# A change to a kernel

A Trainium2 kernel in Tile. Each change is traced through the code before it is run; then its result is given, and at the end why.

## The inputs

From the reference program:

~~~python
D_MODEL = 1024
BATCH = 1
SEQ = 512
DEPTH = 2
GRID_W = 64
CTX_LEN = 256
HEAD_DIM = 64
N_HEADS = D_MODEL // HEAD_DIM
HEADS_A = N_HEADS // 2
HEADS_B = N_HEADS - HEADS_A
GQA_GROUP = 4
KV_A = HEADS_A // GQA_GROUP
KV_B = HEADS_B // GQA_GROUP
WINDOW = 128
Q_BLOCK = 128
HEADS_C = D_MODEL // (2 * HEAD_DIM)
FFN_HIDDEN = ((8 * D_MODEL // 3 + 255) // 256) * 256
ROPE_THETA = 10000.0
EPS = 1e-6
NEG_INF = -1e30
N_EVEN = (DEPTH + 1) // 2
N_ODD = DEPTH // 2
EVEN_IN = (HEADS_A + 2 * KV_A + HEADS_B + 2 * KV_B) * HEAD_DIM
EVEN_OUT = (HEADS_A + HEADS_B) * HEAD_DIM
ODD_IN = 3 * 2 * HEADS_C * HEAD_DIM
ODD_OUT = HEADS_C * 2 * HEAD_DIM
kernel_name = "hybrid_dit_window_axial_diff_prefix"
_drawn_inputs = setup_inputs
def setup_inputs(seed: int = 0) -> dict:
    key = jax.random.key(seed)
    ks = jax.random.split(key, 26)
    f32 = jnp.float32
    def nrm(k, shape, s):
        return jax.random.normal(k, shape, f32) * s
    def gain(k, shape):
        return 1.0 + 0.02 * jax.random.normal(k, shape, f32)
    D, F, d = D_MODEL, FFN_HIDDEN, HEAD_DIM
    return {
        "x": nrm(ks[0], (BATCH, SEQ, D), 1.0),
        "c": nrm(ks[1], (BATCH, D), 1.0),
        "ctx": nrm(ks[2], (BATCH, CTX_LEN, D), 1.0),
        "c_ctx": nrm(ks[3], (D,), 1.0),
        "mod_w": nrm(ks[4], (DEPTH, D, 6 * D), 0.5 * D ** -0.5),
        "mod_b": nrm(ks[5], (DEPTH, 6 * D), 0.02),
        "norm_mix_w": gain(ks[6], (DEPTH, D)),
        "norm_ffn_w": gain(ks[7], (DEPTH, D)),
        "ev_w_in": nrm(ks[8], (N_EVEN, D, EVEN_IN), D ** -0.5),
        "ev_w_out": nrm(ks[9], (N_EVEN, EVEN_OUT, D), EVEN_OUT ** -0.5),
        "ev_qn_a": gain(ks[10], (N_EVEN, d)),
        "ev_kn_a": gain(ks[11], (N_EVEN, d)),
        "ev_qn_b": gain(ks[12], (N_EVEN, d)),
        "ev_kn_b": gain(ks[13], (N_EVEN, d)),
        "ev_sink_a": nrm(ks[14], (N_EVEN, HEADS_A), 0.5),
        "od_w_in": nrm(ks[15], (N_ODD, D, ODD_IN), D ** -0.5),
        "od_w_out": nrm(ks[16], (N_ODD, ODD_OUT, D), ODD_OUT ** -0.5),
        "od_qn": gain(ks[17], (N_ODD, d)),
        "od_kn": gain(ks[18], (N_ODD, d)),
        "od_lq1": nrm(ks[19], (N_ODD, d), 0.1),
        "od_lk1": nrm(ks[20], (N_ODD, d), 0.1),
        "od_lq2": nrm(ks[21], (N_ODD, d), 0.1),
        "od_lk2": nrm(ks[22], (N_ODD, d), 0.1),
        "od_subln": gain(ks[23], (N_ODD, 2 * d)),
        "ffn_w_in": nrm(ks[24], (DEPTH, D, 2 * F), D ** -0.5),
        "ffn_w_out": nrm(ks[25], (DEPTH, F, D), F ** -0.5),
    }
def setup_inputs(seed=0):
    import zlib
    import numpy as np
    out = dict(_drawn_inputs(seed))
    spreads = {}
    factors = {'norm_mix_w': 8.0,
     'norm_ffn_w': 6.625,
     'ev_qn_a': 8.0,
     'ev_kn_a': 8.0,
     'ev_qn_b': 8.0,
     'ev_kn_b': 8.0,
     'ev_sink_a': 8.0,
     'od_qn': 8.0,
     'od_kn': 8.0,
     'od_lq1': 8.0,
     'od_lk1': 8.0,
     'od_lq2': 37.516,
     'od_lk2': 8.0,
     'od_subln': 197.35}
    for name, (base, spread) in spreads.items():
        noise = np.random.default_rng([zlib.crc32(name.encode()), seed]).standard_normal(out[name].shape)
        drawn = base * np.exp(spread * noise) if base else spread * noise
        out[name] = __import__('jax').numpy.asarray(drawn.astype(out[name].dtype))
    for name, factor in factors.items():
        out[name] = (out[name] * factor).astype(out[name].dtype)
    return out
~~~

## The kernel

This version passes the check below. Parts that the changes do not touch are left out, as marked.

~~~python
import math
from contextlib import ExitStack, contextmanager
import numpy as np
import concourse.bass as bass
import concourse.tile as tile
from concourse import mybir
from concourse._compat import with_exitstack
F32 = mybir.dt.float32
F32R = mybir.dt.float32r
BF16 = mybir.dt.bfloat16
AF = mybir.ActivationFunctionType
ALU = mybir.AluOpType
AX = mybir.AxisListType
AP = bass.AP
P = 128
D = 1024
KT = D // P
SEQ = 512
CTX = 256
NT = (SEQ + CTX) // P
NTX = SEQ // P
TOK = SEQ + CTX
HD = 64
FFN = 2816
NF = FFN // P
EPS = 1e-6
NEG = -1e30
GRID_W = 64
THETA = 10000.0
CTX_FIRST = (4, 5, 0, 1, 2, 3)
WBUF = 5
PBUF = 4
MODS0 = (0, 2, 2, 0)
LAM_INIT = 0.8 - 0.6 * math.exp(-0.3)
C_ID, C_S2, C_ONE, C_S4 = 0, 128, 130, 258
C_N = C_S4 + 4
def swap_pairs(ap):
    dims = [list(d) for d in ap.ap]
    step, n = dims[-1]
    return AP(ap.tensor, ap.offset + step, dims[:-1] + [[2 * step, n // 2], [-step, 2]])
def bc(ap, pos, n):
    dims = [list(d) for d in ap.ap]
    return AP(ap.tensor, ap.offset, dims[:pos] + [[0, n]] + dims[pos:])
def dram_rows(ap, n=P):
    return AP(ap.tensor, ap.offset, [[0, n]] + [list(d) for d in ap.ap])
@with_exitstack
def backbone(es: ExitStack, tc: tile.TileContext, x, c, ctx, c_ctx, mod_w, mod_b, norm_mix_w, norm_ffn_w,
# ... lines 48 to 51 left out
    PSUM = bass.MemoryType.PSUM
    cp = es.enter_context(tc.tile_pool(name="cp", bufs=1))
    keep = es.enter_context(tc.tile_pool(name="keep", bufs=1))
    small = es.enter_context(tc.tile_pool(name="small", bufs=6))
    dram = es.enter_context(tc.tile_pool(name="dram", bufs=1, space=bass.MemoryType.DRAM))
    p_1 = es.enter_context(tc.tile_pool(name="p_1", bufs=1, space=PSUM))
    p_sc = None
    turn = {"acc": 0, "tr": 0, "sum": 0}
    def phase_pool(name, side="left", **kw):
        return tc.tile_pool(name=name, bufs=1, side=side, reuse_waits="tile", **kw)
    class Pool:
        def __init__(self, name, side="left", **kw):
            self.cm = phase_pool(name, side, **kw)
            self.pool = self.cm.__enter__()
        def close(self):
            self.cm.__exit__(None, None, None)
    def raw_tile(shape, name):
        return keep.tile(shape, F32, name=name, tag="raw", bufs=2)
    def acc_tile(name, n=512, one=None):
        if one is None:
            one = turn["acc"] = 1 - turn["acc"]
        return p_1.tile([P, 512], F32, name=name, tag=f"acc{one}")[:, :n]
    def z_tile(name, shape):
        return acc_tile(name).rearrange("p (k c) -> p k c", c=P)
    def tr_tile(name, shape, dt=F32, one=None):
        if one is None:
            one = turn["tr"] = 1 - turn["tr"]
        return p_1.tile(shape, dt, name=name, tag=f"tr{one}")
    @contextmanager
    def behind(*names):
        with ExitStack() as st:
            for name in names:
                if name in turn:
                    st.enter_context(tc.issue_after(turn[name].ins))
            yield
    def f32(ap):
        return ap.bitcast(F32)
    cst = cp.tile([P, C_N], F32, name="cst")
    nc.sync.dma_start(cst, consts)
    start = Pool("start")
    rows = start.pool.tile([48, P], F32, name="rows")
# ... lines 93 to 96 left out
    brows = start.pool.tile([96, P], F32, name="brows")
    nc.scalar.dma_start(brows, mod_b.rearrange("l (k p) -> (l k) p", p=P))
    ident = cst[:, C_ID:C_ID + P]
    identr = cp.tile([P, P], F32R, name="identr")
    nc.scalar.copy(identr, ident)
    identb = cp.tile([P, P], BF16, name="identb")
    nc.scalar.copy(identb, ident)
    maskb = cp.tile([P, 2, P], BF16, name="maskb")
    mk = start.pool.tile([P, 2, P], F32, name="mk")
    nc.scalar.dma_start(mk, masks)
    nc.scalar.copy(maskb, mk)
    neghalf = cp.tile([P, 8], F32, name="neghalf")
# ... lines 109 to 112 left out
    cols = cp.tile([P, 48], F32, name="cols")
# ... lines 114 to 116 left out
    bcol = cp.tile([P, 2, 6, KT], F32, name="bcol")
    nc.vector.tensor_copy(bcol.rearrange("p l j k -> p (l j k)"), pb)
    s_pad = cp.tile([P, KT, 32], F32, name="s_pad")
# ... lines 120 to 122 left out
    def rsqrt(ss, n, inv, tag):
        r = small.tile([P, n], F32, name="rs_" + tag, tag="rs_" + tag)
        nc.gpsimd.tensor_scalar(r, ss, inv, EPS, ALU.mult, ALU.add)
        nc.gpsimd.tensor_tensor(r, r, neghalf[:, :n], ALU.pow)
        return r
    modc = [cp.tile([P, 6, KT, 2], F32, name=f"modc{l}") for l in range(2)]
    aff = [cp.tile([P, 2, KT, 2], F32, name=f"aff{l}") for l in range(2)]
    def mod_chunk(l, part, n, new_tile, pool, bank, wide=None, room=("modr", 1)):
        width, pieces = 256, 2
        c0 = part * D + n * width
        ps = p_1.tile([P, width], F32, name="mod", tag=bank) if wide is None else \
            wide.pool.tile([P, 1024], F32, name="mod", tag="sc", bufs=2)[:, :width]
        kp = KT // pieces
        for pc in range(pieces):
            w = new_tile([P, kp, width], "modw")
            nc.sync.dma_start(
                w, mod_w[l, pc * kp * P:(pc + 1) * kp * P, c0:c0 + width].rearrange("(j p) n -> p j n", p=P))
            for a in range(kp):
                k = pc * kp + a
                j = k % 4
                nc.tensor.matmul(ps[32 * j:32 * j + 32, :], s_pad[:, k, :], w[:, a, :],
                                 start=k < 4, stop=k >= 4, tile_position=(0, 32 * j))
        r = pool.tile([P, width], F32, name="modr", tag=room[0], bufs=room[1])
        nc.scalar.copy(r, ps)
        nb = width // P
        k0, k1 = n * nb, (n + 1) * nb
        pc2 = p_1.tile([P, nb, 2], F32, name="modcol", tag=bank)
        for b in range(nb):
            nc.tensor.matmul(pc2[:, b, :], r[:, b * P:(b + 1) * P], sel2, start=True, stop=True)
        add_mod(l, part, k0, k1, pc2, 2)
    def mods_by_pool(chunks, pool, bank=None):
        width = 256
        def bank_tile(name, shape):
            return tr_tile(name, shape) if bank is None else p_1.tile(shape, F32, name=name, tag=bank)
        all_accs = []
        for l, part, n, streams in chunks:
            c0 = part * D + n * width
            accs = [pool.tile([P, width], F32, name="ma", tag="ma", bufs=4) for _ in range(streams)]
            for pc in range(2):
                w = pool.tile([P, 4, width], F32, name="modw", tag="mw", bufs=2)
                nc.sync.dma_start(
                    w, mod_w[l, pc * 4 * P:(pc + 1) * 4 * P, c0:c0 + width].rearrange("(j p) n -> p j n", p=P))
                for i, acc in reversed(list(enumerate(accs))):
                    pr = pool.tile([P, 4, width], F32, name="modp", tag="mp", bufs=1) if i else w
                    for k in range(4):
                        kk = 8 * i + 4 * pc + k
                        nc.scalar.activation(pr[:, k], w[:, k], AF.Copy, scale=cols[:, kk:kk + 1])
                    nc.gpsimd.tensor_add(pr[:, 0:2], pr[:, 0:2], pr[:, 2:4])
                    if pc == 0:
                        nc.gpsimd.tensor_add(acc, pr[:, 0], pr[:, 1])
                    else:
                        nc.gpsimd.tensor_add(pr[:, 0], pr[:, 0], pr[:, 1])
                        nc.gpsimd.tensor_add(acc, acc, pr[:, 0])
            all_accs.extend(accs)
        def finish():
            ps = bank_tile("modrow", [P, width])
            for j, acc in enumerate(all_accs):
                nc.tensor.matmul(ps[32 * j:32 * j + 32, :], cst[:, C_ONE:C_ONE + 32], acc, start=True, stop=True,
                                 tile_position=(0, 32 * j))
            m = len(all_accs)
            r = all_accs[0]
            nc.scalar.copy(r[:32 * m], ps[:32 * m])
            ps = bank_tile("modcol", [P, 2, m])
            for b in range(2):
                nc.tensor.matmul(ps[:, b, :], r[:32 * m, b * P:(b + 1) * P], cst[:32 * m, C_S4:C_S4 + m],
                                 start=True, stop=True)
            i = 0
            for l, part, n, streams in chunks:
                add_mod(l, part, 2 * n, 2 * n + 2, ps[:, :, i:i + streams], streams)
                i += streams
        return finish
    def add_mod(l, part, k0, k1, ps, streams):
        mc = modc[l][:, part, k0:k1, 0:streams]
        nc.vector.tensor_tensor(mc, ps, bc(bcol[:, l, part, k0:k1], 2, streams), ALU.add)
        if part in (1, 4):
            f = 0 if part == 1 else 1
            w0 = 16 + 16 * f + 8 * l
            nc.vector.scalar_tensor_tensor(aff[l][:, f, k0:k1, 0:streams], mc, 1.0,
                                           bc(cols[:, w0 + k0:w0 + k1], 2, streams), ALU.add, ALU.mult)
    gmem = {}
    def gate_mem(l, part, i, bank=None):
        ps = tr_tile("gps", [KT, P]) if bank is None else p_1.tile([KT, P], F32, name="gps", tag=bank)
        nc.tensor.transpose(ps, modc[l][:, part, :, i], ident)
        row = small.tile([KT, P], F32, name="grow", tag="grow", bufs=2)
        nc.vector.tensor_copy(row, ps)
        mem = gmem[l, part, i] = dram.tile([KT, P], F32, name="gmem", tag=f"gmem{l}{part}{i}")
        nc.sync.dma_start(mem, row)
    def gate_row(l, part, i, pool):
        if (l, part, i) not in gmem:
            gate_mem(l, part, i)
        g = pool.tile([P, D], F32, name=f"g{i}", tag=f"g{i}")
        with tc.issue_after(turn["load"].ins):
            nc.sync.dma_start(g, dram_rows(gmem[l, part, i].rearrange("k p -> (k p)")))
        return g
    hT = [[keep.tile([P, KT, SEQ], F32R, name=f"hT{j}", tag=f"hT{j}"), None] for j in range(2)]
    def ctx_room(shape, dtype, name):
        return [keep.tile(shape, dtype, name=f"{name}{j}", tag=f"hTc{j}") for j in range(2)]
    def open_ctx():
        for j, new in enumerate(ctx_room([P, KT, TOK - SEQ], F32R, "hTc")):
            hT[j][1] = new
    open_ctx()
    def cols_T(j, s0, s1):
        return hT[j][0][:, :, s0:s1] if s1 <= SEQ else hT[j][1][:, :, s0 - SEQ:s1 - SEQ]
    def tile_T(j, t):
        return cols_T(j, t * P, (t + 1) * P)
    def norm_steps(t, xt, l, f, pool, tags=(("nh", 2), ("nhc", 2)), room=None, bank=tr_tile, to=None):
        i = 0 if t < NTX else 1
        h, hc = room or (pool.tile([P, KT, P], F32, name=name, tag=tag, bufs=n)
                         for name, (tag, n) in zip(("nh", "nhc"), tags))
        halves = hc if isinstance(hc, list) else [hc[:, 0:4], hc[:, 4:8]]
        ss = small.tile([P, 1], F32, name="nss", tag="nss")
# ... lines 234 to 236 left out
        turn[f"scaled{t}"] = nc.scalar.activation(h, xt, AF.Copy, scale=r)
        yield
        for g in range(2):
            pt = bank("npt", [P, 4, P])
            for k in range(4):
                turn["npt"] = nc.tensor.transpose(pt[:, k, :], h[:, 4 * g + k, :], ident)
# ... lines 243 to 252 left out
            (nc.gpsimd if g else nc.vector).tensor_sub(lo, halves[g], f32(hi))
    def norm_hT(*args, **kw):
        with tc.high_priority(300):
            for _ in norm_steps(*args, **kw):
                pass
    def unit(pool, views, shape, bufs, name, sub=None, new_tile=raw_tile):
        raw = new_tile(shape, name + "r")
        for dst, src in views(raw):
            turn["load"] = nc.sync.dma_start(dst, src)
        p_hi, p_lo = pool if isinstance(pool, tuple) else (pool, pool)
        hi = p_hi.tile(shape, F32R, name=name + "h", tag="whi", bufs=bufs)
        lo = p_lo.tile(shape, F32R, name=name + "l", tag="wlo", bufs=bufs)
        nc.scalar.copy(hi, raw)
        (sub or nc.vector).tensor_sub(lo, raw, f32(hi))
        return hi, lo
    def load_x(t, back=False):
        xt = keep.tile([P, D], F32, name=f"x{t}", tag="xo", bufs=6)
        src, t0 = (out if back else x, t) if t < NTX else (ctx, t - NTX)
        nc.sync.dma_start(xt, src[0, t0 * P:(t0 + 1) * P, :])
        return xt
    def rope_tables(pool, wq, wk):
        rp = raw_tile([P, NTX, 2, HD], "rp")
        nc.sync.dma_start(rp, rope)
        w = pool.tile([P, 2, HD], F32, name="rw", tag="rw")
# ... lines 277 to 279 left out
        tb = pool.tile([P, 2, NTX, 2, HD], F32, name="rt", tag="rt")
# ... lines 281 to 287 left out
    def head_tables(pool, wq, wk, nq, nk):
# ... lines 289 to 291 left out
        w = pool.tile([P, 2, 2, HD], F32, name="rw", tag="rw")
# ... lines 293 to 297 left out
        tb = pool.tile([P, NTX, 2, n, HD], F32, name="rt", tag="rt")
        wc = pool.tile([P, n, HD], F32, name="rc", tag="rc")
# ... lines 300 to 305 left out
    def rotate_all(raw, h0, n, t, wc, tb, pool):
        sq = pool.tile([P, n * HD], F32, name="sq", tag="qz", bufs=2)
        nc.scalar.activation(sq, raw, AF.Square)
        ss = small.tile([P, n], F32, name="qss", tag="qss")
        nc.vector.tensor_reduce(ss, sq.rearrange("p (h d) -> p h d", d=HD), AX.X, ALU.add)
        r = rsqrt(ss, n, 1.0 / HD, "q")
        y = pool.tile([P, n, HD], F32, name="qy", tag="qy", bufs=2)
# ... lines 313 to 316 left out
        z = pool.tile([P, n, HD], F32, name="qz", tag="qz", bufs=2)
# ... lines 318 to 322 left out
    def rotate(raw, nq, nk, t, w, tb, pool):
        n = nq + nk
        sq = pool.tile([P, n * HD], F32, name="sq", tag="qz", bufs=2)
        nc.scalar.activation(sq, raw, AF.Square)
        ss = small.tile([P, n], F32, name="qss", tag="qss")
        nc.vector.tensor_reduce(ss, sq.rearrange("p (h d) -> p h d", d=HD), AX.X, ALU.add)
        r = rsqrt(ss, n, 1.0 / HD, "q")
        y = pool.tile([P, n, HD], F32, name="qy", tag="qy", bufs=2)
        rh = raw.rearrange("p (h d) -> p h d", d=HD)
        parts = [p for p in ((0, 0, nq), (1, nq, nk)) if p[2]]
# ... lines 333 to 336 left out
        z = pool.tile([P, n, HD], F32, name="qz", tag="qz", bufs=2)
# ... lines 338 to 344 left out
    def project(ps, t, ws, c0, c1, ks=range(KT)):
        hs = [tile_T(j, t) for j in range(2)]
        for k in ks:
            whi, wlo = ws[k // 2]
            a, b = whi[:, k % 2, c0:c1], wlo[:, k % 2, c0:c1]
            nc.tensor.matmul(ps, hs[0][:, k, :], a, start=k == 0, stop=False)
            nc.tensor.matmul(ps, hs[0][:, k, :], b, start=False, stop=False)
            nc.tensor.matmul(ps, hs[1][:, k, :], a, start=False, stop=k == KT - 1)
    def residual(xt, ps, g, n, pool=None, eng=nc.vector, rb=2):
        tmp = ps if pool is None else pool.tile([P, 512], F32, name="rtmp", tag="rtmp", bufs=rb)
        nc.vector.tensor_mul(tmp, ps, g[:, n * 512:(n + 1) * 512])
        eng.tensor_add(xt[:, n * 512:(n + 1) * 512], xt[:, n * 512:(n + 1) * 512], tmp)
    def split(pool, src, shape, tag, bufs):
        hi = pool.tile(shape, F32R, name=tag + "h", tag=tag + "h", bufs=bufs)
        lo = pool.tile(shape, F32R, name=tag + "l", tag=tag + "l", bufs=bufs)
        turn[tag] = nc.scalar.copy(hi, src), nc.vector.tensor_sub(lo, src, f32(hi))
        return hi, lo
    def weights0(b, wp, sub, new_tile=raw_tile):
        qc, kc, vc = ((b * 256, 512 + 64 * b, 640 + 64 * b) if b < 2 else
                      (768 + (b - 2) * 256, 1280 + 64 * (b - 2), 1408 + 64 * (b - 2)))
        ws = []
        for u in range(4):
            def views(raw, u=u):
                for c0, c1, s in ((0, 256, qc), (256, 320, kc), (320, 384, vc)):
                    yield raw[:, :, c0:c1], ev_w_in[0, u * 256:(u + 1) * 256, s:s + c1 - c0].rearrange(
                        "(j p) n -> p j n", p=P)
            ws.append(unit(wp, views, [P, 2, 384], WBUF, "wi", sub, new_tile))
        return ws
    def tables0(j, tabs, wp):
        tabs[j] = rope_tables(wp, *((ev_qn_a[0], ev_kn_a[0]) if j == 0 else (ev_qn_b[0], ev_kn_b[0])))
    def in_proj0(b, ws, tabs, wp, st, qp):
        wc, tb = tabs[b // 2]
        kT = st.tile([P, 2, TOK], F32R, name="kT", tag="kT")
        vv = st.tile([P, NT, HD], F32, name="vv", tag="vv")
# ... lines 379 to 381 left out
        for t in CTX_FIRST:
            ps = acc_tile("inps", 384, one=0) if b else p_sc.pool.tile([P, 1024], F32, name="inps", tag="sc", bufs=2)[:, :384]
# ... lines 384 to 386 left out
            raw = wp.tile([P, 384], F32, name="qkv", tag="qkv", bufs=2)
# ... lines 388 to 391 left out
            qd = wp.tile([P, 4, 2, HD], F32R, name="qd", tag="qd", bufs=2)
            nc.scalar.copy(qd[:, :, 0, :], y[:, 0:4])
            nc.vector.tensor_sub(qd[:, :, 1, :], y[:, 0:4], f32(qd[:, :, 0, :]))
            kd = wp.tile([P, 2, 2, HD], F32R, name="kd", tag="kd", bufs=2)
# ... lines 396 to 400 left out
            def late(t=t, qd=qd, kd=kd):
                pt = tr_tile("qpt", [P, 4, P], F32R)
                for h in range(4):
                    nc.tensor.transpose(pt[:, h, :], qd[:, h].rearrange("p a d -> p (a d)"), identr)
                qt = qp.tile([P, 4, P], F32R, name="qt", tag="qt", bufs=6)
                nc.scalar.copy(qt, f32(pt))
                qs[t] = qt
                pk = tr_tile("kpt", [P, 2, P], F32R)
                for j in range(2):
                    nc.tensor.transpose(pk[:, j, :], kd[:, j].rearrange("p a d -> p (a d)"), identr)
                nc.scalar.copy(kT[:, :, t * P:(t + 1) * P], f32(pk))
# ... lines 412 to 414 left out
    def attend0(b, t, state, o_t, sink, negsink, mp):
# ... lines 416 to 432 left out
        P4 = mp.tile([P, 4, TOK], F32, name="Pt", tag="Pt", bufs=2)
        Pt = [P4[:, h, :] for h in range(4)]
        for hp in range(2):
            nm = small.tile([P, 2], F32, name="nm", tag="nm")
            sm = small.tile([P, 2], F32, name="sm", tag="sm")
            hs = 4 * b + 2 * hp
            for hh in range(2):
                sc = p_sc.pool.tile([P, 1024], F32, name="sc", tag="sc", bufs=2)
# ... lines 441 to 450 left out
                if isA:
                    mx = small.tile([P, 1], F32, name="mx", tag="mx")
# ... lines 453 to 458 left out
            if isA:
                es_ = small.tile([P, 2], F32, name="es", tag="es")
# ... lines 461 to 463 left out
            rc = small.tile([P, 2], F32, name="rc", tag="rc")
# ... lines 465 to 486 left out
    def neg_lambda(mp):
        lqk = mp.tile([HD, 4], F32, name="lqk")
        for j, a in enumerate((od_lq1, od_lk1, od_lq2, od_lk2)):
            nc.sync.dma_start(lqk[:, j:j + 1], a.rearrange("o d -> d o"))
        lpr = mp.tile([HD, 2], F32, name="lpr")
# ... lines 492 to 495 left out
        lex = mp.tile([P, 2], F32, name="lex")
        nc.scalar.activation(lex, lps, AF.Exp)
        nlam = mp.tile([P, 1], F32, name="nlam")
# ... lines 499 to 501 left out
    def in_proj1(h, tabs, wp, st, wh, qp, late):
# ... lines 503 to 505 left out
            def views(raw, u=u):
                for j in range(3):
                    yield raw[:, :, j * P:(j + 1) * P], od_w_in[
                        0, u * 256:(u + 1) * 256, j * D + h * P:j * D + (h + 1) * P].rearrange(
                        "(j p) n -> p j n", p=P)
            ws.append(unit(wh, views, [P, 2, 384], WBUF, "wi", nc.gpsimd if h or u % 2 else nc.vector))
        kT = st.tile([P, 2, TOK], F32R, name="kT", tag="kT")
        vv = st.tile([P, NT, P], F32, name="vv", tag="vv")
# ... lines 514 to 516 left out
        if h == 0:
            for t in (4, 0):
                two = p_sc.pool.tile([P, 2, 512], F32, name="inps", tag="sc", bufs=2)
# ... lines 520 to 526 left out
        for t in CTX_FIRST:
# ... lines 528 to 535 left out
            raw = wp.tile([P, 384], F32, name="qkv", tag="qkv", bufs=4)
# ... lines 537 to 541 left out
            if nq:
                qd = wp.tile([P, 2, 2, 2, HD], F32R, name="qd", tag="qd", bufs=3)
# ... lines 544 to 546 left out
            kd = wp.tile([P, 2, 2, HD], F32R, name="kd", tag="kd", bufs=3)
# ... lines 548 to 551 left out
            def transposes(t=t, nq=nq, qd=qd if nq else None, kd=kd):
                if nq:
# ... lines 554 to 557 left out
                    qt = qp.tile([P, 2, 2, P], F32R, name="qt", tag="qt", bufs=5)
# ... lines 559 to 568 left out
    def attend1(h, t, state, o_t, nlam, subln, mp):
        qs, kT, vv = state
        mx = small.tile([P, 2], F32, name="mx", tag="mx")
        sm = small.tile([P, 2], F32, name="sm", tag="sm")
        E = []
        for a in range(2):
            sc = p_sc.pool.tile([P, 1024], F32, name="sc", tag="sc", bufs=2)
# ... lines 576 to 581 left out
            e = mp.tile([P, TOK], F32, name="e", tag="e", bufs=PBUF)
            nc.scalar.activation(e, s, AF.Exp, bias=mx[:, a:a + 1], accum_out=sm[:, a:a + 1])
            E.append(e)
        rc = small.tile([P, 2], F32, name="rc", tag="rc")
        nc.vector.reciprocal(rc, sm)
        rt = small.tile([P, 1], F32, name="rt", tag="rt")
# ... lines 588 to 592 left out
        for g0, m in ((0, 4), (4, 2)):
# ... lines 594 to 596 left out
            PT = mp.tile([P, 4, P], F32, name="PT", tag="PT", bufs=3)
# ... lines 598 to 606 left out
        ss = small.tile([P, 1], F32, name="oss", tag="oss")
        o1 = mp.tile([P, P], F32, name="o1", tag="o1", bufs=2)
# ... lines 609 to 611 left out
    def out_units(wp, w_out, subs=(nc.gpsimd,), rooms=(raw_tile,)):
        ws = []
        for k in range(KT):
            def views(raw, k=k):
                yield raw, w_out[0, k * P:(k + 1) * P, :]
            ws.append(unit(wp, views, [P, D], 8, "wo", subs[k % len(subs)], rooms[k % len(rooms)]))
        return ws
    class OutProj:
        def __init__(self, l, ws, o_t, xs, pool):
            self.l, self.ws, self.o_t, self.xs, self.g = l, ws, o_t, xs, {}
            for i in range(2 if l == 0 else 1):
                self.g[i] = gate_row(l, 2, i, pool)
        def operand(self, t):
# ... lines 625 to 631 left out
            for q in range(2):
# ... lines 633 to 637 left out
                nc.vector.tensor_sub(olo[:, 4 * q:4 * q + 4], pt, f32(ohi[:, 4 * q:4 * q + 4]))
        def sums(self, t, bank=None, pool=None, add=nc.vector):
            ohi, olo = tile_T(0, t), tile_T(1, t)
            for n in range(2):
                ps = acc_tile("ops", one=bank)
                for k in range(KT):
                    a, b = (z[:, n * 512:(n + 1) * 512] for z in self.ws[k])
                    nc.tensor.matmul(ps, ohi[:, k, :], a, start=k == 0, stop=False)
                    nc.tensor.matmul(ps, ohi[:, k, :], b, start=False, stop=False)
                    nc.tensor.matmul(ps, olo[:, k, :], a, start=False, stop=k == KT - 1)
                residual(self.xs[t], ps, self.g[0 if t < NTX else 1], n, pool, add, 1)
    PRODUCTS = {"P1": ("G1", "B11", 0), "P2": ("G2", "B21", 2), "P3": ("S4", "B22", 1), "P4": ("U2", "T4", 0),
                "P5": ("S1", "T1", 1), "P6": ("S2", "T2", 0), "P7": ("S3", "T3", 0)}
    QUARTERS = ("G1", "U1", "G2", "U2")
    def block_order(first_half, second_half, hooks=None):
        order = [(0, w + "1") for w in QUARTERS] + [first_half, (1, "P1"), (1, "P2")]
        order += [(0, w + "2") for w in QUARTERS] + [second_half] + [(1, p) for p in ("P5", "P6", "P3", "P7")]
        for f in range(2, NF):
            order += [(f, "P1"), (f, "P5"), (f - 1, "P4")] + [(f, p) for p in ("P6", "P2", "P7", "P3")]
            order += (hooks or {}).get(f, [])
        return order + [(NF - 1, "P4")]
    def raw_quarters():
        wide = []
        def first_raw(name):
            i = QUARTERS.index(name) % 2
            if not i:
                wide.append(raw_tile([P, 2, 4, P], "wr"))
            return wide[-1][:, i]
        return first_raw
    def gate_up_blocks(l, N, H, order, first_raw, next_raw, ring, ahead, early, tmp, deep, hid, singles, z, after, done=None):
        raw, sums, ops, psum, tmps = {}, {}, {}, {}, {}
        def uses(f, p):
            return p[:2] if p in plain else PRODUCTS[p][0]
        plain = [w + th for w in QUARTERS for th in "12"]
        steps = [s for s in order if not callable(s)]
        last = {(f, uses(f, p)): i for i, (f, p) in enumerate(steps)}
        need = list(dict.fromkeys((f, uses(f, p)) for f, p in steps))
        loaded = 0
        def load(f):
            nonlocal loaded
            while loaded <= min(f, NF - 1):
                for name in QUARTERS:
                    c0 = loaded * P + (FFN if name[0] == "U" else 0)
                    u = int(name[1]) - 1
                    w = raw[loaded, name] = (first_raw if loaded == 0 else next_raw)(name)
                    turn["load"] = nc.sync.dma_start(
                        w, ffn_w_in[l, u * 512:(u + 1) * 512, c0:c0 + P].rearrange("(j p) n -> p j n", p=P))
                loaded += 1
# ... lines 686 to 701 left out
        def operand(n):
            source(n + 1)
            if n < len(need):
                w = raw[need[n]]
                hi, lo = early[n] if n < len(early) else (
                    ring.tile([P, 4, P], F32R, name=name, tag=name, bufs=ahead) for name in ("wbh", "wbl"))
# ... lines 708 to 715 left out
        def bank(f, i):
            if (f, i) not in psum:
                b = i if isinstance(i, int) else i[0]
                psum[f, i] = z("pz") if b == 2 else singles.pool.tile([P, 512], F32, name=f"p{b}", tag=f"p{b}", bufs=2)
            return psum[f, i]
        def product(f, p):
# ... lines 722 to 734 left out
            def copied(tag):
                c = tmps[f, tag] = tmp.tile([P, N], F32, name=tag, tag=tag, bufs=deep)
                nc.scalar.copy(c, ps)
            def small_tile():
                return tmp.tile([P, N], F32, name="c2", tag="c2", bufs=1)
            def gates():
                if (f, "cg") not in tmps:
                    tmps[f, "cg"] = tmp.tile([P, 2 * N], F32, name="cg", tag="cg", bufs=deep)
                return tmps[f, "cg"]
# ... lines 744 to 786 left out
    def split_into(to, src):
        hi, lo = to
        nc.scalar.copy(hi, src)
        nc.vector.tensor_sub(lo, src, f32(hi))
    def way_out0(xs, hidm, pool, places_w, places_h, hooks, done):
        held = 2
        g = [gate_row(0, 5, i, pool) for i in range(2)]
        for p, tiles in enumerate(((4, 5, 0), (1, 2, 3))):
            banks = [singles.pool.tile([P, 512], F32, name="dps", tag=tag, bufs=2) for tag in ("p0", "p0", "p1", "p1")]
            banks += [p_1.tile([P, 512], F32, name="dps", tag=tag) for tag in (("tr0", "tr1"), ("acc0", "acc1"))[p]]
            places = [(t, n) for t in tiles for n in range(2)]
            ready = {}
            raws = raw_tile([P, len(places_w), 3, P], "hr") if not p else None
            def ready_hid(f):
                def views(raw):
                    yield raw, ffn_w_out[0, f * P:(f + 1) * P, :]
                early = not p and f < len(places_w)
                raw = raws[:, f] if early else pool.tile([P, 3, P], F32, name="hr", tag="hr", bufs=3)
                for a, b, t in ((0, 2, 4), (2, 3, 0)) if not p else ((0, 3, 1),):
                    nc.sync.dma_start(raw[:, a:b], hidm[f][:, t * P:(t + b - a) * P].rearrange("p (t c) -> p t c", c=P))
                if early:
                    wr = raw_tile([P, D], "wdr")
                    turn["load"] = nc.sync.dma_start(wr, ffn_w_out[0, f * P:(f + 1) * P, :])
                    w, h = places_w[f], places_h[f]
                    split_into(w, wr.rearrange("p (k c) -> p k c", k=4))
                else:
                    w = [z.rearrange("p (k c) -> p k c", k=4) for z in unit(pool, views, [P, D], 3, "wd")]
                    h = [pool.tile([P, 3, P], F32R, name=name, tag=name, bufs=3) for name in ("hdh", "hdl")]
                split_into(h, raw)
                ready[f] = h, w
            def sums(f, i):
                (t, n), ps = places[i], banks[i]
                hh, hl = (z[:, tiles.index(t)] for z in ready[f][0])
                a, b = (z[:, 2 * n:2 * n + 2, :] for z in ready[f][1])
                nc.tensor.matmul(ps, hh, a, start=f == 0, stop=False)
                nc.tensor.matmul(ps, hh, b, start=False, stop=False)
                nc.tensor.matmul(ps, hl, a, start=False, stop=f == NF - 1)
            for f in range(NF - held):
                ready_hid(f)
                for i in range(len(places)):
                    sums(f, i)
                for call in hooks.get((p, f), ()):
                    call()
            for f in range(NF - held, NF):
                ready_hid(f)
            for i, (t, n) in enumerate(places):
                for f in range(NF - held, NF):
                    sums(f, i)
                residual(xs[t], banks[i], g[0 if t < NTX else 1], n)
                done(t, n)
    def way_out1(xs, hidr, pool, places_w, places_h):
        banks = [p_1.tile([P, 512], F32, name="dps", tag=tag) for tag in ("tr0", "tr1", "acc0", "acc1")]
        banks += [singles.pool.tile([P, 512], F32, name="dps", tag=tag, bufs=2) for tag in ("p0", "p0", "p1", "p1")]
        places = [(t, n) for t in range(NTX) for n in range(2)]
        held = 4
        ready = {}
        def ready_hid(f):
            def views(raw):
                yield raw, ffn_w_out[1, f * P:(f + 1) * P, :]
# ... lines 846 to 851 left out
            else:
                w = [z.rearrange("p (k c) -> p k c", k=4) for z in unit(pool, views, [P, D], 5, "wd")]
                h = [pool.tile([P, 2, SEQ // 2], F32R, name=name, tag=name, bufs=5) for name in ("hdh", "hdl")]
                split_into(h, hidr[f].rearrange("p (k c) -> p k c", k=2))
            ready[f] = h, w
        def sums(f, i):
            (t, n), ps = places[i], banks[i]
            hh, hl = (z[:, t // 2, t % 2 * P:(t % 2 + 1) * P] for z in ready[f][0])
            a, b = (z[:, 2 * n:2 * n + 2, :] for z in ready[f][1])
            nc.tensor.matmul(ps, hh, a, start=f == 0, stop=False)
            nc.tensor.matmul(ps, hh, b, start=False, stop=False)
            nc.tensor.matmul(ps, hl, a, start=False, stop=f == NF - 1)
# ... lines 864 to 876 left out
        def __init__(self):
            self.new = self.last = None
        def push(self, gen):
            self.flush()
            self.new, self.last = gen, self.new
            next(gen)
            if self.last:
                next(self.last)
        def step(self):
            next(self.new)
            self.flush()
        def flush(self):
            for _ in self.last or ():
                pass
            self.last = None
        def end(self):
            self.flush()
            for _ in self.new:
                pass
    class Staggered:
        def __init__(self):
            self.last = ()
        def push(self, gen):
            next(gen)
            self.flush()
            self.last = gen
        def flush(self):
            for _ in self.last:
                pass
            self.last = ()
    def start_tile(shape, name):
        return start.pool.tile(shape, F32, name=name, tag="mw", bufs=6)
    def start_mod(n):
        for part in range(2):
            mod_chunk(0, part, n, raw_tile if n == 3 and part == 0 else start_tile, start.pool, f"acc{part}", p_sc)
# ... lines 912 to 917 left out
    xT = start.pool.tile([P, KT, TOK], F32, name="xT")
    for t in CTX_FIRST:
        h = start.pool.tile([P, D], F32, name="nh", tag="nh", bufs=2)
        ss = small.tile([P, 1], F32, name="nss", tag="nss")
# ... lines 922 to 944 left out
    at = Pool("mix0")
    sink = at.pool.tile([P, 8], F32, name="sink")
    nc.sync.dma_start(sink, dram_rows(ev_sink_a[0]))
    negsink = at.pool.tile([P, 8], F32, name="negsink")
# ... lines 949 to 953 left out
    for _ in proj:
        pass
    o_t = [keep.tile([P, KT, P], F32, name=f"o{t}", tag="xo", bufs=6) for t in range(NT)]
    att = Pairs()
    for b in range(4):
        order = CTX_FIRST if b < 3 else tuple(range(NT))
# ... lines 960 to 1019 left out
    b2 = [[blk.pool.tile([P, 4, half], F32R, name=f"b{kh + 1}2{j}") for j in range(2)] for kh in range(2)]
    rh = [rawh.pool.tile([P, 4, half], F32, name=f"rawh{kh}") for kh in range(2)]
    wide = rawh.pool.tile([P, 4 * half], F32, name="nhs")
    first = rawh.pool.tile([P, 2, 4, P], F32R, name="first")
    nc.scalar.activation(small.tile([P, 1], F32, name="nss", tag="nss"), neghalf[:, 0:1], AF.Silu)
    norms = {}
    for t in range(nh_tiles, NT):
        h = wide[:, :D].rearrange("p (k c) -> p k c", c=P)
        c0 = (t - nh_tiles) * P
        norms[t] = norm_steps(t, xs[t], 0, 1, None, room=(h, [z[:, :, c0:c0 + P] for z in rh]),
                              bank=tr_tile if t < NT - 1 else z_tile, to=lambda j, g, c0=c0: b2[g][j][:, :, c0:c0 + P])
        with tc.high_priority(300):
            if t < NT - 1:
                for _ in norms[t]:
                    pass
            else:
                next(norms[t])
    opa.close()
    wp.close()
# ... lines 1039 to 1043 left out
    t13 = [[blkt.pool.tile([P, 4, half], F32R, name=f"t{i}{j}") for j in range(2)] for i in (1, 3)]
    t2 = [z.rearrange("p k c -> p (k c)")[:, :4 * half].rearrange("p (k c) -> p k c", c=half)
          for z in ctx_room([P, KT, TOK - SEQ], F32R, "hTt")]
    H = {f"B{kh + 1}1": [hT[j][0][:, 4 * kh:4 * kh + 4, 0:half] for j in range(2)] for kh in range(2)}
    H |= {"B12": b2[0], "B22": b2[1], "T1": t13[0], "T2": t2, "T3": t13[1], "T4": b2[0]}
    mods0 = []
    def differences():
        t1 = wide.rearrange("p (k c) -> p k c", c=half)
        (h11, l11), (b12, b22) = (f32(z) for z in H["B11"]), rh
        with tc.high_priority(300):
            for _ in norms[NT - 1]:
                pass
            nc.vector.tensor_sub(t1, b12, h11)
            nc.gpsimd.tensor_sub(b12, b22, b12)
# ... lines 1058 to 1062 left out
    def last_difference():
        h21, l21 = (f32(z) for z in H["B21"])
        b22 = rh[1]
        with tc.high_priority(300):
            nc.vector.tensor_sub(b22, h21, b22)
            nc.vector.tensor_add(b22, b22, l21)
            split_into(H["T4"], b22)
        rawh.close()
        mods0.append(Pool("mods0"))
    hidm = [dram.tile([P, TOK], F32, name=f"hidm{f}", tag=f"hidm{f}") for f in range(NF)]
    stage = {}
    def hid_stage(f):
        if f not in stage:
            stage[f] = tmp.pool.tile([P, TOK], F32, name="hid", tag="hid", bufs=1)
        return stage[f]
    def hid_store(f):
        nc.sync.dma_start(hidm[f], stage.pop(f))
    def one_z(name):
        return acc_tile(name, one=0)
    def mod_by_pe(n):
        def call():
            pool = mods0[0].pool
            mod_chunk(0, 5, n, lambda shape, name: pool.tile(shape, F32, name=name, tag="mw", bufs=2), pool, "acc1",
                      room=("ma", 4))
            if n == 3:
                for i in range(2):
                    gate_mem(0, 5, i, "acc1")
        return call
    waiting = []
    def mod_start(chunks, pool, bank):
        return lambda: waiting.append(mods_by_pool(chunks, pool().pool, bank))
    def mod_end(*parts):
        def call():
            waiting.pop(0)()
            for part in parts:
                gate_mem(1, part, 0, "acc1")
        return call
    def next_raw0(name):
        return ring.pool.tile([P, 4, P], F32, name="wr", tag="wr", bufs=6)
    rest = [(1, part, n, 2 if part < 2 else 1) for part in range(6) for n in range(4)]
    groups = [rest[2 * i:2 * i + 2] for i in range(4)] + [rest[8 + 4 * i:12 + 4 * i] for i in range(4)]
    hooks = {f: [mod_by_pe(f - 2)] for f in range(2, 6)}
    for i, f in enumerate((6, 9, 12, 15, 18)):
        hooks.setdefault(f, []).append(mod_start(groups[i], lambda: mods0[0], "acc1"))
        hooks.setdefault(f + 2, []).append(mod_end(*((2,) if i == 4 else ())))
    with tc.manual_schedule(engines={mybir.EngineType.PE}):
        gate_up_blocks(0, half, H, block_order(differences, last_difference, hooks), raw_quarters(), next_raw0, ring.pool, 6,
                       [(first[:, 0], first[:, 1])], tmp.pool, 1, hid_stage, singles, one_z, "scaled4", hid_store)
        tmp.close()
        ring.close()
        blkt.close()
        mods0[0].close()
        blk.close()
        out0 = Pool("out0")
        mods1 = Pool("mods1", "right")
        late_norms = {}
        def finish_norm(t):
            def call():
                with tc.high_priority(300):
                    for _ in late_norms[t]:
                        pass
            return call
        def done0(t, n):
            if n == 0:
                return
            if t < NTX:
                nc.sync.dma_start(out[0, t * P:(t + 1) * P, :], xs[t])
            late_norms[t] = norm_steps(t, xs[t], 1, 0, out0.pool, (("nh", 2), ("nhc", 1)))
            if t in (4, 5, 0):
                with tc.high_priority(300):
                    next(late_norms[t])
        hooks = {(0, 1): [mod_start(groups[5], lambda: mods1, "acc1")], (0, 6): [mod_end()],
                 (0, 7): [mod_start(groups[6], lambda: mods1, "acc1")], (0, 12): [mod_end()],
                 (0, 13): [mod_start(groups[7], lambda: mods1, "acc1")], (0, 19): [mod_end(5), mods1.close, open_ctx],
                 (1, 2): [finish_norm(4)], (1, 3): [finish_norm(5)], (1, 4): [finish_norm(0)]}
        way_out0(xs, hidm, out0.pool, [[z[:, :, 0:256] for z in H[b]] for b in ("B11", "B21")],
                 [[z[:, j].rearrange("p (t c) -> p t c", c=P) for z in t2] for j in range(2)], hooks, done0)
    with tc.high_priority(300):
        for t in (1, 2, 3):
            for _ in late_norms[t]:
                pass
    singles.close()
    p_sc = Pool("p_sc1", space=PSUM)
# ... lines 1146 to 1148 left out
    whi = Pool("whi", "right")
# ... lines 1150 to 1153 left out
    at = Pool("mix1")
    subln = at.pool.tile([P, P], F32, name="subln")
# ... lines 1156 to 1161 left out
    def stream():
        for h in range(8):
            proj = in_proj1(h, tabs, wp.pool, states[(7 - h) % 3].pool, wh, at.pool, late)
            state[h] = next(proj)
            yield from proj
    tiles = stream()
    emitted = 0
    def emit(n):
        nonlocal emitted
        while emitted < min(n, 8 * NT):
            next(tiles)
            emitted += 1
    emit(NT)
    o_t = [keep.tile([P, D], F32, name=f"o{t}", tag="xo", bufs=6) for t in range(NTX)]
    xs = [None] * NTX
    for h in range(8):
        for t in range(NTX):
            att.push(attend1(h, t, state[h], o_t, nlam, subln, at.pool))
            if h == 7 and t == 0:
# ... lines 1181 to 1188 left out
                ws = out_units(wp.pool, od_w_out, (nc.gpsimd, nc.vector), (raw_tile, raw_tile, lambda shape, name:
                               opa.pool.tile(shape, F32, name=name, tag="wor", bufs=1)))
# ... lines 1191 to 1204 left out
    def slot(name, pool, shape=(P, 4, SEQ), dtype=F32):
        return pool.pool.tile(list(shape), dtype, name=name, tag="hid", bufs=3)
    nc.scalar.activation(small.tile([P, 1], F32, name="nss", tag="nss"), neghalf[:, 0:1], AF.Silu)
    rh = [slot(f"rawh{kh}", low) for kh in range(2)]
    first = [slot("first0", low, (P, 4, 4, P), F32R)]
    nh = ctx_room([P, 2, KT, P], F32, "nroom")
    norms = []
    for t in range(NTX):
        norms.append(norm_steps(t, xs[t], 1, 1, None, room=(nh[t // 2][:, t % 2], [z[:, :, t * P:(t + 1) * P] for z in rh]),
                                bank=tr_tile if t < 3 else z_tile))
# ... lines 1215 to 1228 left out
    def hid_group(f):
        new = slot("hid", high if f in (0, 16, 20) else low)
        hidr.update({f + j: new[:, j] for j in range(4)})
    tc2 = ctx_room([P, KT, TOK - SEQ], F32R, "hTt")
    t1 = [hop.pool.tile([P, 4, half], F32R, name=f"t1{j}") for j in range(2)]
    cut = lambda z, kh, th: z[:, 4 * kh:4 * kh + 4, half * th:half * (th + 1)]
    whole = [hT[j][0] for j in range(2)]
    H = {f"B{kh + 1}{th + 1}": [cut(z, kh, th) for z in whole] for kh in range(2) for th in range(2)}
    H |= {"T1": t1, "T2": [z[:, 0:4, :] for z in tc2], "T3": [z[:, 4:8, :] for z in tc2], "T4": H["B12"]}
    b11, b12, b21, b22 = (z[:, :, half * th:half * (th + 1)] for z in rh for th in range(2))
    def differences():
        with tc.high_priority(300):
            for _ in norms[3]:
                pass
            for name, dst, a, b, eng in (("T1", b11, b12, b11, nc.vector), ("T2", b11, b22, b11, nc.vector),
                                         ("T3", b12, b22, b12, nc.gpsimd), ("T4", b21, b21, b11, nc.vector)):
                eng.tensor_sub(dst, a, b)
                if name != "T4":
                    split_into(H[name], dst)
    def last_difference():
        with tc.high_priority(300):
            split_into(H["T4"], b21)
    def hid_room(f):
        if f not in hidr:
            hid_group(f)
        return hidr[f]
    early = [(z[:, 2 * j], z[:, 2 * j + 1]) for z in first for j in range(2)]
    first_raw = raw_quarters()
    def next_raw(name):
        return ring.pool.tile([P, 4, P], F32, name="wr", tag="wr", bufs=8)
# ... lines 1259 to 1295 left out
_INS = ["x", "c", "ctx", "c_ctx", "mod_w", "mod_b", "norm_mix_w", "norm_ffn_w",
# ... lines 1297 to 1299 left out
_OUTS = [((1, SEQ, D), "float32")]
def kernel(**inputs):
# ... lines 1302 to 1307 left out
    arrays, args = {}, []
    for name in _INS:
        a = np.ascontiguousarray(inputs[name])
        arrays[f"in_{name}_dram"] = a
        args.append(nc.dram_tensor(f"in_{name}_dram", a.shape, _mybir.dt.from_np(a.dtype), kind="ExternalInput").ap())
    for i, (shape, dtype) in enumerate(_OUTS):
        dt = _mybir.dt.from_np(np.dtype(dtype))
        args.append(nc.dram_tensor(f"out_{i}_dram", shape, dt, kind="ExternalOutput").ap())
# ... lines 1316 to 1321 left out
~~~

## The check

Each version is built for the chip and then run in the instruction-level simulator with its race detector on. The run must end, and the outputs must be finite and agree with the reference within bounds. A version can fail by a data race, a semaphore race, a deadlock, NaN or inf, wrong values, a read of memory that it has not written, or a refusal by the build. The simulator fills memory that was never written with NaN and refuses most reads of bytes that still belong to an earlier tile. Tile gives a tile its slot at its first write; tiles of one tag take their slots in the order in which the code first writes them, while other ready work may be reordered; a deadlock over slots is found when the kernel is built.

## Change 1, to the kernel above

~~~diff
--- before.py
+++ after.py
@@ -127,7 +127,7 @@
         return r
     modc = [cp.tile([P, 6, KT, 2], F32, name=f"modc{l}") for l in range(2)]
     aff = [cp.tile([P, 2, KT, 2], F32, name=f"aff{l}") for l in range(2)]
-    def mod_chunk(l, part, n, new_tile, pool, bank, wide=None, room=("modr", 1)):
+    def mod_steps(l, part, n, new_tile, pool, bank, wide=None, room=("modr", 1)):
         width, pieces = 256, 2
         c0 = part * D + n * width
         ps = p_1.tile([P, width], F32, name="mod", tag=bank) if wide is None else \
@@ -144,12 +144,16 @@
                                  start=k < 4, stop=k >= 4, tile_position=(0, 32 * j))
         r = pool.tile([P, width], F32, name="modr", tag=room[0], bufs=room[1])
         nc.scalar.copy(r, ps)
+        yield
         nb = width // P
         k0, k1 = n * nb, (n + 1) * nb
         pc2 = p_1.tile([P, nb, 2], F32, name="modcol", tag=bank)
         for b in range(nb):
             nc.tensor.matmul(pc2[:, b, :], r[:, b * P:(b + 1) * P], sel2, start=True, stop=True)
         add_mod(l, part, k0, k1, pc2, 2)
+    def mod_chunk(*args, **kw):
+        for _ in mod_steps(*args, **kw):
+            pass
     def mods_by_pool(chunks, pool, bank=None):
         width = 256
         def bank_tile(name, shape):
@@ -182,6 +186,7 @@
             m = len(all_accs)
             r = all_accs[0]
             nc.scalar.copy(r[:32 * m], ps[:32 * m])
+            yield
             ps = bank_tile("modcol", [P, 2, m])
             for b in range(2):
                 nc.tensor.matmul(ps[:, b, :], r[:32 * m, b * P:(b + 1) * P], cst[:32 * m, C_S4:C_S4 + m],
@@ -190,7 +195,7 @@
             for l, part, n, streams in chunks:
                 add_mod(l, part, 2 * n, 2 * n + 2, ps[:, :, i:i + streams], streams)
                 i += streams
-        return finish
+        return finish()
     def add_mod(l, part, k0, k1, ps, streams):
         mc = modc[l][:, part, k0:k1, 0:streams]
         nc.vector.tensor_tensor(mc, ps, bc(bcol[:, l, part, k0:k1], 2, streams), ALU.add)
@@ -653,7 +658,7 @@
         order = [(0, w + "1") for w in QUARTERS] + [first_half, (1, "P1"), (1, "P2")]
         order += [(0, w + "2") for w in QUARTERS] + [second_half] + [(1, p) for p in ("P5", "P6", "P3", "P7")]
         for f in range(2, NF):
-            order += [(f, "P1"), (f, "P5"), (f - 1, "P4")] + [(f, p) for p in ("P6", "P2", "P7", "P3")]
+            order += [(f, "P1"), (f, "P5"), (f - 1, "P4")] + [(f, p) for p in (("P6", "P2", "P3", "P7") if f < NF - 1 else ("P6", "P2", "P7", "P3"))]
             order += (hooks or {}).get(f, [])
         return order + [(NF - 1, "P4")]
     def raw_quarters():
@@ -1079,32 +1084,38 @@
         nc.sync.dma_start(hidm[f], stage.pop(f))
     def one_z(name):
         return acc_tile(name, one=0)
+    waiting = []
     def mod_by_pe(n):
         def call():
             pool = mods0[0].pool
-            mod_chunk(0, 5, n, lambda shape, name: pool.tile(shape, F32, name=name, tag="mw", bufs=2), pool, "acc1",
-                      room=("ma", 4))
-            if n == 3:
-                for i in range(2):
-                    gate_mem(0, 5, i, "acc1")
+            waiting.append(mod_steps(0, 5, n, lambda shape, name: pool.tile(shape, F32, name=name, tag="mw", bufs=2), pool,
+                                     "acc1", room=("ma", 4)))
+            next(waiting[-1])
         return call
-    waiting = []
     def mod_start(chunks, pool, bank):
         return lambda: waiting.append(mods_by_pool(chunks, pool().pool, bank))
-    def mod_end(*parts):
+    def mod_rows():
+        next(waiting[0])
+    def mod_cols():
+        for _ in waiting.pop(0):
+            pass
+    def gates_out(*gates):
         def call():
-            waiting.pop(0)()
-            for part in parts:
-                gate_mem(1, part, 0, "acc1")
+            for l, part, i in gates:
+                gate_mem(l, part, i, "acc1")
         return call
     def next_raw0(name):
         return ring.pool.tile([P, 4, P], F32, name="wr", tag="wr", bufs=6)
     rest = [(1, part, n, 2 if part < 2 else 1) for part in range(6) for n in range(4)]
     groups = [rest[2 * i:2 * i + 2] for i in range(4)] + [rest[8 + 4 * i:12 + 4 * i] for i in range(4)]
-    hooks = {f: [mod_by_pe(f - 2)] for f in range(2, 6)}
+    hooks = {2: [mod_by_pe(0)]}
+    for n in range(1, 4):
+        hooks[n + 2] = [mod_cols, mod_by_pe(n)]
+    hooks[6] = [mod_cols, mod_start(groups[0], lambda: mods0[0], "acc1")]
+    hooks[7] = [gates_out((0, 5, 0), (0, 5, 1))]
     for i, f in enumerate((6, 9, 12, 15, 18)):
-        hooks.setdefault(f, []).append(mod_start(groups[i], lambda: mods0[0], "acc1"))
-        hooks.setdefault(f + 2, []).append(mod_end(*((2,) if i == 4 else ())))
+        hooks.setdefault(f + 2, []).append(mod_rows)
+        hooks[f + 3] = [mod_cols] + ([mod_start(groups[i + 1], lambda: mods0[0], "acc1")] if i < 4 else [])
     with tc.manual_schedule(engines={mybir.EngineType.PE}):
         gate_up_blocks(0, half, H, block_order(differences, last_difference, hooks), raw_quarters(), next_raw0, ring.pool, 6,
                        [(first[:, 0], first[:, 1])], tmp.pool, 1, hid_stage, singles, one_z, "scaled4", hid_store)
@@ -1131,10 +1142,11 @@
             if t in (4, 5, 0):
                 with tc.high_priority(300):
                     next(late_norms[t])
-        hooks = {(0, 1): [mod_start(groups[5], lambda: mods1, "acc1")], (0, 6): [mod_end()],
-                 (0, 7): [mod_start(groups[6], lambda: mods1, "acc1")], (0, 12): [mod_end()],
-                 (0, 13): [mod_start(groups[7], lambda: mods1, "acc1")], (0, 19): [mod_end(5), mods1.close, open_ctx],
-                 (1, 2): [finish_norm(4)], (1, 3): [finish_norm(5)], (1, 4): [finish_norm(0)]}
+        start = [mod_start(groups[i], lambda: mods1, "acc1") for i in (5, 6, 7)]
+        hooks = {(0, 0): [gates_out((1, 2, 0)), start[0]], (0, 6): [mod_rows], (0, 7): [mod_cols, start[1]],
+                 (0, 13): [mod_rows], (0, 14): [mod_cols, start[2]], (1, 0): [mod_rows],
+                 (1, 1): [mod_cols, mods1.close, open_ctx], (1, 2): [gates_out((1, 5, 0))],
+                 (1, 4): [finish_norm(4)], (1, 6): [finish_norm(5)], (1, 8): [finish_norm(0)]}
         way_out0(xs, hidm, out0.pool, [[z[:, :, 0:256] for z in H[b]] for b in ("B11", "B21")],
                  [[z[:, j].rearrange("p (t c) -> p t c", c=P) for z in t2] for j in range(2)], hooks, done0)
     with tc.high_priority(300):
~~~

### Trace

1. The diff in order:
 - `mod_chunk` becomes generator `mod_steps` with a `yield` between `nc.scalar.copy(r, ps)` and the `modcol` matmuls. It touches tag `bank` and the room for `r`. A draining `mod_chunk` wrapper is added.
 - `finish` in `mods_by_pool` gets a `yield` between the copy to `r` and the `modcol` tile, and `return finish()` hands back a generator.
 - `block_order`: P3 and P7 swap places for f < NF - 1. They use banks 1 and 0.
 - New hook helpers: `mod_rows`, `mod_cols`, `gates_out`. `mod_by_pe` now only starts its chunk. Tags are `acc1`, `ma`, `mw`.
 - The hooks of the block phase are respread over f = 2..21.
 - The hooks of `way_out0` are respread. Some now sit at (1, 0), (1, 1) and (1, 2), and `finish_norm` moves to (1, 4), (1, 6), (1, 8).

2. `mod_steps` through the wrapper: `start_mod` calls `mod_chunk(...)`, and the `for` loop runs the generator to its end, so the instructions come in the old sequence. This closes at once.

3. `finish()` as a generator: `mods_by_pool` itself has no `yield` at its own level, so its loads, activations and adds are still traced when `mod_start` runs. Only the nested body is deferred. `next(waiting[0])` runs to the `yield`, and `for _ in waiting.pop(0)` runs the rest. The closure values `all_accs` and `chunks` belong to that call. No wrong chunk can be named.

4. P3/P7 swap. P3 reads ("S4", "B22") into bank 1 and P7 reads ("S3", "T3") into bank 0. At f = 2..20 the order is P1, P5, P4 of f - 1, P6, P2, P3, P7; at 21 it is the old one. `last` and `need` are computed from `steps`, so operands follow the new order. The bodies that copy and combine the sums in `product` are left out, so nothing is built on them.

5. Block-phase hooks by hand. f=2: `mod_by_pe(0)` appends a generator and writes `mod`, and `r` takes tag `ma`. f=3: `mod_cols` pops it, then chunk 1 starts. f=4 and 5 do the same for chunks 2 and 3. f=6: `mod_cols` finishes chunk 3, and group 0 starts. f=7: `gates_out((0,5,0),(0,5,1))` reads `modc[0]` part 5, whose four chunks were all added by f=6. f=8: `mod_rows` of group 0. f=9: `mod_cols`, start of group 1. The pattern repeats: rows at 11, 14, 17, 20 and cols at 12, 15, 18, 21. f=21 exists, since `range(2, NF)` ends at 21, and `waiting` is empty afterwards.

6. Could tag `acc1` cross itself here? `p_1` has bufs=1. At each f, `mod` is read by the copy before `modcol` is written, and `add_mod` reads `modcol` before the next `mod`. `one_z` uses `acc_tile(name, one=0)`, which is `acc0`. No held `acc1` tile has its release behind a waiting PE instruction, so this part is safe.

7. Tag `ma` has bufs=4. Group 0 has 2 chunks times 2 streams = 4 accumulators; group 4 has 4 chunks times 1 stream = 4. The next group's accumulators are traced after `mod_cols` of the old one, so the matmuls reading `r` come earlier in PE order. `mods0[0].close()` follows the last `mod_cols`. This is sound.

8. `way_out0`, pass p=0. Banks are p0, p0, p1, p1, tr0, tr1, so `acc1` is free. (0,0): `gates_out((1,2,0))`, with part 2 complete from f=21, then group 5 starts. (0,6) rows; (0,7) cols and group 6; (0,13) rows; (0,14) cols and group 7. All `acc1` tiles here retire without needing later bank sums. Group 7 is left waiting in `waiting[0]` when pass 0 ends.

9. Pass p=1. The bank line is `banks += [p_1.tile([P, 512], F32, name="dps", tag=tag) for tag in (("tr0", "tr1"), ("acc0", "acc1"))[p]]`. With p=1, banks[4] is `acc0` and banks[5] is `acc1`. `places` has 3 x 2 = 6 entries, so i = 0..5. At f=0 the loop runs `sums(0, i)` for all six. `sums(0, 5)` writes banks[5] with `start=f == 0`, and this first write gives it the only `acc1` slot.

10. When is that slot freed? Its last accessors are the matmuls of `sums(21, 5)` and the read in `residual(xs[t], banks[5], ...)` after the loop. The sum stays open over f = 0..21, so the tile is live for the whole pass.

11. What does the hook at (1, 0) ask for? After `sums(0, 0..5)` the loop does `for call in hooks.get((p, f), ())`, so it calls `mod_rows`. That resumes group 7's `finish`: `ps = bank_tile("modrow", [P, width])` with bank "acc1" becomes `p_1.tile(..., tag="acc1")`, and four matmuls write it. The slot is held by banks[5], so the first of these matmuls must wait for that tile's release.

12. Could the matmul be placed later, after the bank is freed? The phase is inside `with tc.manual_schedule(engines={mybir.EngineType.PE})`, so PE keeps the order of the code: `sums(0,5)`, modrow matmuls, `sums(1,0)` and onwards. The modrow matmul waits for the release of banks[5]; the release waits for `residual`; `residual` waits for `sums(21,5)`; and that stands behind the modrow matmul on PE. The Trainium skill's PSUM Partial Sum Buffer and TensorE pages say that matmuls start and complete in program order, and only LDWEIGHTS is pulled ahead, so no chip reordering breaks the cycle.

13. Could the old placement have had the same cycle? Its last `acc1` users were at (0, 19), in pass 0, before banks[5] was first written, and its pass 1 hooks were only `finish_norm`, which use `tr_tile`. Those tags are free in pass 1. So the move itself creates the cycle. (1,1) `modcol` and (1,2) `gps` ask for `acc1` in the same way.

14. Remaining places: `open_ctx` at (1,1) comes before `finish_norm` at (1,4), so the context halves exist under that name when the norm writes them. `mods1.close` follows the last `mod_cols`. No fault is added here.

15. Weighing: the block-phase hooks, generator handling and gate reads close. The `acc1` request at (1, 0) is certain on every schedule, because one slot is held by an open accumulation whose end lies behind the waiter on the same ordered queue. No earlier step shows a refusal of another kind. The forecast is a slot deadlock, found when the kernel is built.

Verdict before the run: it deadlocks (chance of passing: 3 in 100).

### Result

The version deadlocked.

~~~text
DeadlockException: Deadlock detected!
Tile modrow_9645 (needed by I-9646, InstMatmult from kernel.py::184) is waiting for a slot of tag 'acc1' of pool 'p_1' (bufs=1); all of that tag's slots are held by dps_9614.
Tile nh_9601 (needed by I-9604, InstActivation from kernel.py::240) is waiting for a slot of tag 'nh' (without tag= or offset=, a tile's tag is its name) of pool 'out0' (bufs=2); all of that tag's slots are held by nh_9552, nh_9576.
Tile hdh_9765 (needed by I-9767, InstTensorCopy from kernel.py::794) is waiting for a slot of tag 'hdh' (without tag= or offset=, a tile's tag is its name) of pool 'out0' (bufs=3); all of that tag's slots are held by hdh_9659, hdh_9699, hdh_9735.
Tile hr_9891 (needed by I-9892, InstDMACopy from kernel.py::811) is waiting for a slot of tag 'hr' (without tag= or offset=, a tile's tag is its name) of pool 'out0' (bufs=3); all of that tag's slots are held by hr_9757, hr_9809, hr_9839.
Tile wdh_9761 (needed by I-9763, InstTensorCopy from kernel.py::270) is waiting for a slot of tag 'whi' of pool 'out0' (bufs=3); all of that tag's slots are held by wdh_9655, wdh_9695, wdh_9731.
Tile wdr_9841 (needed by I-9842, InstDMACopy from kernel.py::266) is waiting for a slot of tag 'raw' of pool 'keep' (bufs=2); all of that tag's slots are held by wdr_9759, wdr_9811.
If the tiles on a line above must be live at the same time, raise bufs= for their tag or give some of them another tag.
  line 1328, in kernel: with _tile.TileContext(nc, schedule_with_timeline_sim=True) as tc:
~~~

## Trying a fix

Step 12 of the trace already names this cycle: `modrow_9645` is the tile asked for at (1, 0), and its holder `dps_9614` is banks[5] of pass 1. The `modcol` and `gps` requests of step 13 need another bank too; `tr0` and `tr1` serve pass 1.

~~~diff
--- before.py
+++ after.py
@@ -1143,8 +1143,8 @@
                 with tc.high_priority(300):
                     next(late_norms[t])
-        start = [mod_start(groups[i], lambda: mods1, "acc1") for i in (5, 6, 7)]
+        start = [mod_start(groups[i], lambda: mods1, "acc1" if i < 7 else None) for i in (5, 6, 7)]
         hooks = {(0, 0): [gates_out((1, 2, 0)), start[0]], (0, 6): [mod_rows], (0, 7): [mod_cols, start[1]],
                  (0, 13): [mod_rows], (0, 14): [mod_cols, start[2]], (1, 0): [mod_rows],
-                 (1, 1): [mod_cols, mods1.close, open_ctx], (1, 2): [gates_out((1, 5, 0))],
+                 (1, 1): [mod_cols, mods1.close, open_ctx], (1, 2): [lambda: gate_mem(1, 5, 0)],
                  (1, 4): [finish_norm(4)], (1, 6): [finish_norm(5)], (1, 8): [finish_norm(0)]}
         way_out0(xs, hidm, out0.pool, [[z[:, :, 0:256] for z in H[b]] for b in ("B11", "B21")],
~~~

With bank None, `modrow`, `modcol` and `gps` of group 7 take `tr0` and `tr1`, whose pass 0 sums end before pass 1 starts on PE. Each new tile is read by a copy or add that needs no later matmul, so the cycle is gone. The remaining risk is a fault behind it: `mods1` now stays open into pass 1, and the three `finish_norm` calls come later, with `nh` at two slots. Both look sound. Chance of passing: 88 in 100.

The patched version passed the check.

The pass confirms that moving group 7's tiles off `acc1` ends the deadlock; the patched version was not run on a chip. The open sums of pass 1 hold `p0`, `p1`, `acc0` and `acc1`, so `tr0` and `tr1` are free of them. The patch removes the cycle itself and keeps every hook at its new place; group 7 now shares its tags with `finish_norm`. Ending group 7 by (0, 19) would be another place.

## Why change 1 failed

The rule that decides the case is that `p_1` has bufs=1, so each tag holds one live tile, and under `tc.manual_schedule` a request on PE can never be met if the tile that holds the slot still needs a matmul that stands behind the request on PE. The rule comes from the code and the message. The earlier kernel was protected because its last `acc1` hook, `mod_end(5)`, sat at (0, 19), before pass 1 took the bank.

On a chip. The build stops while the instructions are being ordered, so no program exists and nothing reaches a chip.

The trace in hindsight. The forecast was right. Steps 9 to 12 decided it, and they hold: banks[5] on `acc1`, six places summed at f=0, the hook asking for the same single slot, and PE order closing the cycle. Step 13 gave the reason why the old placement was safe. Step 4 left the P3/P7 swap open, because most of the body of `product` is left out; the patched version keeps that swap and passes, though no run tests it alone. The uses at (1, 1) and (1, 2) named in step 13 were not reached in the failing run; the patched version moves both to the `tr` tags.

To carry over. When a hook that takes a PSUM tag is moved in a phase whose PE order is fixed, list the tags that open accumulations hold at the new point. Check that the tag for which the hook asks does not have all its slots held until sums placed behind the hook.
